# A change to a kernel

A Trainium2 kernel in Tile. Each change is traced through the code before it is run; then its result is given, and at the end why.

## The inputs

From the reference program:

~~~python
D_MODEL = 1024
BATCH = 1
SEQ = 1024
DEPTH = 2
CTX_LEN = 256
GRID_W = 64
N_MIXERS = 3
MIXER_POOL = 0
MIXER_ATTN = 1
MIXER_RET = 2
POOL_WINDOWS = (2, 4, 8, 16)
POOL_GROUP = D_MODEL // 4
ATTN_HEADS = 8
ATTN_KV_HEADS = 2
ATTN_HEAD_DIM = D_MODEL // ATTN_HEADS
ATTN_GROUP = ATTN_HEADS // ATTN_KV_HEADS
Q_BLOCK = 128
ROPE_THETA = 10000.0
RET_HEADS = 4
RET_DK = D_MODEL // RET_HEADS
RET_DV = 2 * D_MODEL // RET_HEADS
RET_CHUNK = 128
D_FF = 2816
CONV_WIDTH = 3
EPS = 1e-6
kernel_name = 'hybrid_pool_gqa_retention_convffn_dit'
_drawn_inputs = setup_inputs
def setup_inputs(seed: int = 0) -> dict:
    key = jax.random.key(seed)
    ks = jax.random.split(key, 22)
    n_pool, n_attn, n_ret = _layer_counts()
    d = D_MODEL
    def nrm(k, shape):
        return jax.random.normal(k, shape, jnp.float32)
    def w(k, shape, fan_in, gain=1.0):
        return nrm(k, shape) * (gain * fan_in ** -0.5)
    def ones_noise(k, shape):
        return 1.0 + 0.05 * nrm(k, shape)
    decay_base = jnp.asarray(np.log(2.0 ** (5 + np.arange(RET_HEADS)) - 1.0).astype(np.float32))
    return {
        'x': nrm(ks[0], (BATCH, SEQ, d)),
        'c': nrm(ks[1], (BATCH, d)),
        'ctx': nrm(ks[2], (BATCH, CTX_LEN, d)),
        'c_ctx': nrm(ks[3], (d,)),
        'ada_w': w(ks[4], (DEPTH, d, 6 * d), d, 0.5),
        'ada_b': 0.01 * nrm(ks[5], (DEPTH, 6 * d)),
        'norm_w': ones_noise(ks[6], (DEPTH, 2, d)),
        'pool_w': w(ks[7], (n_pool, 4, POOL_GROUP, POOL_GROUP), POOL_GROUP),
        'pool_b': 0.01 * nrm(ks[8], (n_pool, d)),
        'pool_scale': ones_noise(ks[9], (n_pool, d)),
        'attn_w_qkv': w(ks[10], (n_attn, d, (ATTN_HEADS + 2 * ATTN_KV_HEADS) * ATTN_HEAD_DIM), d),
        'attn_q_gain': ones_noise(ks[11], (n_attn, ATTN_HEAD_DIM)),
        'attn_k_gain': ones_noise(ks[12], (n_attn, ATTN_HEAD_DIM)),
        'attn_w_o': w(ks[13], (n_attn, ATTN_HEADS * ATTN_HEAD_DIM, d), ATTN_HEADS * ATTN_HEAD_DIM),
        'ret_w_in': w(ks[14], (n_ret, d, 2 * RET_HEADS * RET_DK + 2 * RET_HEADS * RET_DV), d),
        'ret_decay_logit': decay_base[None, None, :] + 0.1 * nrm(ks[15], (n_ret, 2, RET_HEADS)),
        'ret_gn_w': ones_noise(ks[16], (n_ret, RET_HEADS * RET_DV)),
        'ret_w_out': w(ks[17], (n_ret, RET_HEADS * RET_DV, d), RET_HEADS * RET_DV),
        'ffn_w_up': w(ks[18], (DEPTH, d, 2 * D_FF), d),
        'ffn_conv_w': w(ks[19], (DEPTH, CONV_WIDTH, 2 * D_FF), CONV_WIDTH),
        'ffn_conv_b': 0.01 * nrm(ks[20], (DEPTH, 2 * D_FF)),
        'ffn_w_down': w(ks[21], (DEPTH, D_FF, d), D_FF),
    }
def setup_inputs(seed=0):
    import zlib
    import numpy as np
    out = dict(_drawn_inputs(seed))
    spreads = {}
    factors = {'ctx': 8.0,
     'c_ctx': 3.441,
     'ada_b': 3.839,
     'pool_b': 8.0,
     'pool_scale': 3.914,
     'attn_q_gain': 8.0,
     'attn_k_gain': 8.0,
     'ffn_conv_b': 8.0}
    for name, (base, spread) in spreads.items():
        noise = np.random.default_rng([zlib.crc32(name.encode()), seed]).standard_normal(out[name].shape)
        drawn = base * np.exp(spread * noise) if base else spread * noise
        out[name] = __import__('jax').numpy.asarray(drawn.astype(out[name].dtype))
    for name, factor in factors.items():
        out[name] = (out[name] * factor).astype(out[name].dtype)
    return out
~~~

## The kernel

This version passes the check below. Parts that the changes do not touch are left out, as marked.

~~~python
from contextlib import ExitStack
import numpy as np
import concourse.bass as bass
import concourse.tile as tile
from concourse import mybir
from concourse.masks import make_identity
from concourse._compat import with_exitstack
F32 = mybir.dt.float32
F32R = mybir.dt.float32r
AF = mybir.ActivationFunctionType
ALU = mybir.AluOpType
AX = mybir.AxisListType
PSUM = bass.MemoryType.PSUM
DRAM = bass.MemoryType.DRAM
P = 128
D = 1024
KT = D // P
LAT = 1024
CTX = 256
TOK = LAT + CTX
NT = TOK // P
NLT = LAT // P
DFF = 2816
NJ = DFF // P
HEADS = 8
KVH = 2
HD = 128
EPS = 1e-6
GRID_W = 64
ROPE_THETA = 10000.0
WINDOWS = (2, 4, 8, 16)
SEGS = ((0, LAT), (LAT, CTX))
HEAP = 216
TM = 176
CH0 = ((0, 512), (512, 512), (1024, 256))
BAND = sum(P + w - 1 for w in WINDOWS)
BOFF = [sum(P + v - 1 for v in WINDOWS[:g]) for g in range(4)]
EOFF = [sum(v // 2 for v in WINDOWS[:g]) for g in range(4)]
EOFF += [sum(v // 2 for v in WINDOWS) + sum(v // 2 - 1 for v in WINDOWS[:g]) for g in range(4)]
EDGE = sum(v - 1 for v in WINDOWS)
CH1 = ((0, 512), (512, 512))
def _rope_table():
    pos = np.arange(LAT)
    axis = HD // 2
    inv = np.float32(ROPE_THETA) ** (-np.arange(0, axis, 2, dtype=np.float32) / np.float32(axis))
    row = (pos // GRID_W).astype(np.float32)[:, None] * inv
    col = (pos % GRID_W).astype(np.float32)[:, None] * inv
    t = np.concatenate([np.cos(row), np.cos(col), np.sin(row), np.sin(col)], axis=1)
    return np.ascontiguousarray(t.astype(np.float32))
def _band_table():
# ... lines 51 to 55 left out
        def block(q, count):
            inside = (p >= q - h) & (p < q + h)
            return inside * (np.float32(1) / count.astype(np.float32)) - (p == q).astype(np.float32)
# ... lines 59 to 66 left out
def backbone(ctx: ExitStack, tc: tile.TileContext, io, out: bass.AP, dbg=None):
# ... lines 68 to 71 left out
    dram = ctx.enter_context(tc.tile_pool(name="dram", bufs=1, space=DRAM))
    x2_d = dram.tile([LAT, D], F32, name="x2_d")
    row_d = dram.tile([4, D], F32, name="row_d")
    nc.alloc_sbuf_tensor("arena", [P, HEAP * 256], F32)
    arena0 = nc.sbuf_base - HEAP * 1024
    cp = ctx.enter_context(tc.tile_pool(name="const", bufs=1))
    pp = ctx.enter_context(tc.tile_pool(name="psum", bufs=1, space=PSUM))
    ident = cp.tile([P, P], F32, name="ident")
    ones = cp.tile([P, 2, 32], F32, name="ones")
    c_t = cp.tile([P, KT, 32], F32, name="c_t")
    cols = cp.tile([P, 160], F32, name="cols")
    conv = [cp.tile([P, 4, 2 * NJ], F32, name=f"conv{l}") for l in range(2)]
    gain = cp.tile([P, 2, HD], F32, name="gain")
    mod = cp.tile([P, 2, 6, 2, KT], F32, name="mod")
    mixa = cp.tile([P, 2, KT], F32, name="mixa")
    mixb = cp.tile([P, 2, KT], F32, name="mixb")
    st = cp.tile([P, 4, 16], F32, name="st")
    hs = cp.tile([P, 4, 4, 8], F32, name="hs")
    stt = cp.tile([P, 8, 4], F32, name="stt")
    placed = {}
    psum = pp.tile([P, 8 * 512], F32, name="psum")
    def at(kb, *shape, r=False):
        n, o = int(np.prod(shape)), int(round(kb * 1024))
        key = o, n, r
        if key not in placed:
            placed[key] = nc.alloc_sbuf_tensor_at(
                f"a{o}_{n}{'r' if r else ''}", [P, n], F32R if r else F32, offset=arena0 + o).ap()
        v = placed[key]
        if len(shape) == 2:
            v = v.rearrange("p (a b) -> p a b", b=shape[1])
        elif len(shape) == 3:
            v = v.rearrange("p (a b c) -> p a b c", b=shape[1], c=shape[2])
        return v
    class Ring:
        def __init__(self, items):
            self.items, self.n = list(items), 0
        def __call__(self):
            self.n += 1
            return self.items[(self.n - 1) % len(self.items)]
    def bank(b):
        return psum[:, b * 512 : (b + 1) * 512]
    tm_lat, tm_ctx = at(TM, NLT, D), at(TM + 4 * NLT, NT - NLT, D)
    def tm(i, *cut):
        v = tm_lat[:, i] if i < NLT else tm_ctx[:, i - NLT]
        return v[:, cut[0] : cut[1]] if cut else v
    def tm_pair(i):
        return tm_lat[:, i : i + 2] if i < NLT else tm_ctx
    make_identity(nc, ident)
    nc.gpsimd.memset(ones, 0.0)
    for s in range(2):
        nc.gpsimd.memset(ones[:, s, s : s + 1], 1.0)
    nc.gpsimd.memset(c_t, 0.0)
    def split(hi, lo, src, lo_eng=None):
        nc.scalar.copy(hi, src)
        (lo_eng or nc.gpsimd).tensor_tensor(out=lo, in0=src, in1=hi.bitcast(F32), op=ALU.subtract)
    def mm3(ps, lh, ll, rh, rl, first, last):
        nc.tensor.matmul(ps, lh, rh, start=first, stop=False)
        nc.tensor.matmul(ps, lh, rl, start=False, stop=False)
        nc.tensor.matmul(ps, ll, rh, start=False, stop=last)
    def rstd_a(ss, n_mean, m, r):
        nc.vector.tensor_scalar(out=m, in0=ss, scalar1=1.0 / n_mean, scalar2=EPS, op0=ALU.mult, op1=ALU.add)
        nc.scalar.activation(r, m, AF.Sqrt)
    def rstd_b(m, r, t):
        nc.vector.reciprocal(r, r)
        nc.vector.scalar_tensor_tensor(out=t, in0=m, scalar=-0.5, in1=r, op0=ALU.mult, op1=ALU.mult)
        nc.vector.tensor_tensor(out=t, in0=t, in1=r, op=ALU.mult)
        nc.vector.scalar_tensor_tensor(out=r, in0=t, scalar=1.5, in1=r, op0=ALU.add, op1=ALU.mult)
    def rstd_from(ss, n_mean, m, r, t):
        rstd_a(ss, n_mean, m, r)
        rstd_b(m, r, t)
    todo = []
    def on(t, *fns):
        for fn in fns:
            todo.append((t, len(todo), fn))
    raw = Ring(at(160 + 4 * q, D) for q in range(4))
    dts = [(at(10 * k, TOK, r=True), at(10 * k + 5, TOK, r=True)) for k in range(KT)]
    pwl = [(at(o, 4, 2, 256, r=True), at(o + 8, 4, 2, 256, r=True)) for o in (88, 120)]
    pwr = at(144, 4, 2, 256)
    bands = [at(112 + 2.125 * v, BAND) for v in range(3)]
    scaled = [at(112 + 2.125 * (3 + i), BAND) for i in range(NT)]
    edges = at(139.75, EDGE)
    zero = at(152, 512, r=True)[0:1]
    ones_t, stage, rcc, r0 = (at(156 + 0.5 * q, P) for q in range(4))
    r1, rc = at(152, P), [at(152.5 + 0.5 * q, P) for q in range(4)]
    arow0, shrow = Ring(at(158 + q, 256) for q in range(2)), at(154.5, 256)
    mixrow = [at(80 + 4 * s, D) for s in range(2)]
    brow = [at(144 + 4 * s, D) for s in range(2)]
    xh2 = [at(o, D) for o in (104, 108, 112, 116, 96, 100, 136, 140, 148, 132)]
    ys = Ring(at(o, D) for o in (140, 136))
    one = Ring(bank(b) for b in range(7))
    nc.gpsimd.memset(ones_t, 1.0)
    for i in range(NT):
        src = x_in[i * P : (i + 1) * P] if i < NLT else ctx_in[(i - NLT) * P : (i - NLT + 1) * P]
# ... lines 165 to 170 left out
            nc.sync.dma_start(rcc[8:16], io["c_ctx"].rearrange("(k p) -> k p", p=P))
    def rows_load():
        nc.sync.dma_start(r0[0:48], ada_b_rows(io, 0))
        nc.sync.dma_start(r0[48:80], io["norm_w"].rearrange("l s (k p) -> (l s k) p", p=P))
        nc.sync.dma_start(r0[80:88], io["pool_b"].rearrange("l (k p) -> (l k) p", p=P))
        nc.sync.dma_start(r0[88:96], io["pool_scale"].rearrange("l (k p) -> (l k) p", p=P))
    def rows_load2():
        nc.sync.dma_start(r1[0:48], ada_b_rows(io, 1))
        for l in range(2):
            nc.sync.dma_start(rc[2 * l][0:88], io["ffn_conv_w"][l, 0:2].rearrange("t (k p) -> (t k) p", p=P))
            nc.sync.dma_start(rc[2 * l + 1][0:44], io["ffn_conv_w"][l, 2].rearrange("(k p) -> k p", p=P))
            nc.sync.dma_start(rc[2 * l + 1][44:88], io["ffn_conv_b"][l].rearrange("(k p) -> k p", p=P))
        nc.sync.dma_start(gain[:, 0], io["attn_q_gain"].partition_broadcast(P).rearrange("p a b -> p (a b)"))
        nc.sync.dma_start(gain[:, 1], io["attn_k_gain"].partition_broadcast(P).rearrange("p a b -> p (a b)"))
    loads, loaded, used = [], {}, set()
    units0 = (1, 2, 0, 4, 3, 5)
    tenant = {}
    def queue(key, kb, fn):
        loads.append((tenant.get(kb), fn))
        tenant[kb] = key
    def pump(key=None):
        used.add(key)
        while loads and loads[0][0] in used:
            loads.pop(0)[1]()
    def queue_ada(n, kb):
        def fn():
            u, k = units0[n // KT], n % KT
            loaded[n] = at(kb, D)
            nc.sync.dma_start(loaded[n], ada_w[0, k * P : (k + 1) * P, u * D : (u + 1) * D])
        queue(n, kb, fn)
    def pw_in():
        for g in range(4):
            nc.sync.dma_start(pwr[:, g], io["pool_w"][0, g].rearrange("(k p) c -> p k c", p=P))
    adab = [cols[:, 16:64], cols[:, 112:160]]
    normw = cols[:, 64:96].rearrange("p (l s k) -> p l s k", l=2, s=2)
    poolb = cols[:, 96:104]
    poolscale = cols[:, 104:112]
    def rows_in(src, a, b):
        pt, n = one(), b - a
        nc.tensor.transpose(pt[:, 0:n], src[0:n], ident[0:n, 0:n])
        nc.vector.tensor_copy(cols[:, a:b], pt[:, 0:n])
    def silu_c():
        nc.scalar.activation(c_t[:, :, 0], cols[:, 0:8], AF.Silu)
        nc.scalar.activation(c_t[:, :, 1], cols[:, 8:16], AF.Silu)
    def rows_in2():
        pt = bank(6)
        nc.tensor.transpose(pt[:, 0:48], r1[0:48], ident[0:48, 0:48])
        nc.vector.tensor_copy(cols[:, 112:160], pt[:, 0:48])
        for l in range(2):
            pt = bank(6)
            nc.tensor.transpose(pt[:, 0:88], rc[2 * l][0:88], ident[0:88, 0:88])
            nc.tensor.transpose(pt[:, 88:176], rc[2 * l + 1][0:88], ident[0:88, 0:88])
            nc.vector.tensor_copy(conv[l], pt[:, 0:176].rearrange("p (t k) -> p t k", t=4))
    def to_row(src, n, r, ps, stg):
        nc.tensor.transpose(ps[0 : n * KT, 0:P], src, ident)
        nc.vector.tensor_copy(stg[0 : n * KT], ps[0 : n * KT, 0:P])
        nc.sync.dma_start(row_d[r : r + n].rearrange("s (k p) -> (s k) p", p=P), stg[0 : n * KT])
    def row_in(dst, r):
        nc.sync.dma_start(dst, row_d[r : r + 1].partition_broadcast(P).rearrange("p a b -> p (a b)"))
    def ada_mm(n):
        wt, k, ps = loaded.pop(n), n % KT, bank(7)[:, 0:256]
        for j in range(4):
            nc.tensor.matmul(
                ps[32 * j : 32 * j + 32], c_t[:, k, :], wt[:, j * 256 : (j + 1) * 256],
                start=k == 0, stop=k == KT - 1, tile_position=(0, 32 * j))
        pump(n)
    def turned_rows(row, pt):
        for b in range(2):
            nc.tensor.transpose(pt[:, b * P : (b + 1) * P], row[:, b * P : (b + 1) * P], ident)
        return pt[:, 0:256].rearrange("p (b j r) -> p b j r", b=2, j=4)
    def ada_row():
        row = arow0()
        nc.vector.tensor_copy(row, bank(7)[:, 0:256])
        arows.append(row)
    arows = []
    def ada_turn(u, pt):
        ptv = turned_rows(arows.pop(), pt)
        bias = adab[0][:, u * 8 : u * 8 + 8].rearrange("p (j b) -> p b j", b=2)
        for s in range(2):
            nc.vector.tensor_tensor(
                out=mod[:, 0, u, s].rearrange("p (j b) -> p b j", b=2), in0=ptv[:, :, :, s], in1=bias, op=ALU.add)
    def scale_cols(l, sub, streams):
        for s in range(streams):
            m = mod[:, l, 3 * sub + 1, s]
            nc.vector.scalar_tensor_tensor(
                out=m, in0=m, scalar=1.0, in1=normw[:, l, sub], op0=ALU.add, op1=ALU.mult)
    ss, mm_, rs, tt_ = (st[:, q, 0:NT] for q in range(4))
    def square(i, out_, on_act):
        if on_act:
            nc.scalar.activation(out_, tm(i), AF.Square, accum_out=ss[:, i : i + 1])
        else:
            nc.vector.scalar_tensor_tensor(
                out=out_, in0=tm(i), scalar=1.0, in1=tm(i), op0=ALU.mult, op1=ALU.mult, accum_out=ss[:, i : i + 1])
    def rstd_of(a, b):
        rstd_from(ss[:, a:b], D, mm_[:, a:b], rs[:, a:b], tt_[:, a:b])
    def make_bands():
        nc.gpsimd.memset(ys.items[0][0:1], 0.0)
        nc.scalar.copy(zero, ys.items[0][0:1, 0:512])
        o = 0
        for v in (1, 2):
            nc.gpsimd.tensor_copy(bands[v], bands[0])
            for g, w in enumerate(WINDOWS):
                n = w // 2 if v == 1 else w // 2 - 1
                q = BOFF[g] + (w // 2 - 1 if v == 1 else P)
                if n:
                    nc.gpsimd.tensor_copy(bands[v][:, q : q + n], edges[:, o : o + n])
                o += n
    def scale_band(i):
        v = 1 if i in (0, NLT) else 2 if i in (NLT - 1, NT - 1) else 0
        nc.vector.tensor_scalar(out=scaled[i], in0=bands[v], scalar1=rs[:, i : i + 1], scalar2=1.0,
                                op0=ALU.mult, op1=ALU.mult)
    def window(kt, o, n):
        g = kt // 2
        w = WINDOWS[g]
        so, sn = next((a, m) for a, m in SEGS if a <= o < a + m)
        tiles = list(range(o // P, (o + n) // P))
        tiles += [i for i in (tiles[0] - 1, tiles[-1] + 1) if so <= i * P < so + sn]
        parts = []
        for i in tiles:
            first = i * P - w // 2 + 1
            a, b = max(first, o), min(i * P + P + w // 2, o + n)
            if a < b:
                parts.append((i, a, b, BOFF[g] - first))
        ps = one()
        nc.tensor.matmul(ps[:, 0:n], zero[:, 0:P], zero[:, 0:n], start=True, stop=False)
        for q, (i, a, b, sh) in enumerate(parts):
            nc.tensor.matmul(ps[:, a - o : b - o], tm(i, kt * P, (kt + 1) * P), scaled[i][:, a + sh : b + sh],
                             start=False, stop=q == len(parts) - 1)
        hi, lo = (d[:, o : o + n] for d in dts[kt])
        split(hi, lo, ps[:, 0:n], nc.vector)
    def fold_scale(s, kt):
        g, b = divmod(kt, 2)
        hi, lo, a = pwl[s][0][:, g, b], pwl[s][1][:, g, b], mod[:, 0, 1, s, kt : kt + 1]
        nc.scalar.activation(hi, pwr[:, g, b], AF.Copy, scale=a)
        nc.vector.scalar_tensor_tensor(out=lo, in0=pwr[:, g, b], scalar=a, in1=hi.bitcast(F32),
                                       op0=ALU.mult, op1=ALU.subtract)
    pairs = Ring(psum[:, q * D : (q + 1) * D] for q in range(2))
    def mix_cols():
        for s in range(2):
            nc.vector.tensor_tensor(out=mixa[:, s], in0=mod[:, 0, 2, s], in1=poolscale, op=ALU.mult)
    def mix(i):
        s = int(i >= NLT)
        ps = pairs()
        for g in range(4):
            for b in range(2):
                hi, lo = (d[:, i * P : (i + 1) * P] for d in dts[2 * g + b])
                mm3(ps[:, g * 256 : (g + 1) * 256], hi, lo, pwl[s][0][:, g, b], pwl[s][1][:, g, b], b == 0, b == 1)
        mixps[i] = ps
    mixps = {}
    def mix_out(i, eng):
        y = ys()
        nc.vector.tensor_tensor(out=y, in0=mixps.pop(i), in1=mixrow[int(i >= NLT)], op=ALU.mult)
        eng.tensor_tensor(out=tm(i), in0=tm(i), in1=y, op=ALU.add)
    zs = at(152, KT, 32)
    def shift_a():
        nc.gpsimd.memset(zs, 0.0)
        for s in range(2):
            sh = mod[:, 0, 0, s]
            for g, w in enumerate(WINDOWS):
                k2 = slice(2 * g, 2 * g + 2)
                nc.vector.tensor_scalar(out=zs[:, k2, s], in0=sh[:, k2], scalar1=float(w), scalar2=1.0 / w,
                                        op0=ALU.mult, op1=ALU.mult)
            nc.vector.tensor_tensor(out=zs[:, :, s], in0=zs[:, :, s], in1=sh, op=ALU.subtract)
    def shift_b(ps):
        for b in range(2):
            for g in range(4):
                nc.tensor.matmul(ps[32 * g : 32 * g + 32, 0:256], zs[:, 2 * g + b], pwr[:, g, b],
                                 start=b == 0, stop=b == 1, tile_position=(0, 32 * g))
        nc.vector.tensor_copy(shrow, ps[:, 0:256])
    def shift_c(ps):
        ptv = turned_rows(shrow, ps)
        for s in range(2):
            m = mixb[:, s].rearrange("p (g b) -> p b g", b=2)
            nc.vector.tensor_tensor(out=m, in0=ptv[:, :, :, s], in1=poolb.rearrange("p (g b) -> p b g", b=2), op=ALU.add)
            nc.vector.tensor_tensor(out=mixb[:, s], in0=mixb[:, s], in1=mixa[:, s], op=ALU.mult)
    def add_bias(i, eng):
        eng.tensor_tensor(out=tm(i), in0=tm(i), in1=brow[int(i >= NLT)], op=ALU.add)
    def square2(i):
        square(i, xh2[i], True)
    def norm2(i):
        nc.vector.tensor_scalar(out=xh2[i], in0=tm(i), scalar1=rs[:, i : i + 1], scalar2=None, op0=ALU.mult)
    def arrive(n):
        return 20.9 + 1.46 * n + 3 * (n > KT)
    raw_kb = (160, 164, 168, 172)
    tenant.update({kb: "windows" for kb in (112, 116)})
    slots = 2 * (raw_kb + (80, 84, 104, 108)) + 2 * (raw_kb + (104, 108, 112, 116)) + 2 * raw_kb
    for n in range(5 * KT):
        queue_ada(n, slots[n])
        if n == 7:
            queue("pw", None, pw_in)
    rows_load()
    on(8, lambda: rows_in(rcc, 0, 16), silu_c)
    on(9, make_bands)
    on(25, lambda: rows_in(r0, 16, 112))
    junk = Ring(at(64 + 4 * q, D) for q in range(4))
    for i in range(NT):
        on(5 + 1.46 * i, lambda i=i: square(i, junk(), i % 2 == 0))
    on(12.8, lambda: rstd_of(0, 5))
    on(20.5, lambda: rstd_of(5, NT))
    for i in range(NT):
        on(15 if i < 5 else 22.5, lambda i=i: scale_band(i))
    for kt in range(KT):
        on(15.8 + 1.4 * kt, lambda kt=kt: window(kt, 0, 512))
        on(28 + 1.8 * kt, lambda kt=kt: window(kt, 512, 512))
        on(42 + 0.8 * kt, lambda kt=kt: window(kt, LAT, CTX))
    on(49, lambda: pump("windows"))
    for n in range(5 * KT):
        on(arrive(n), lambda n=n: ada_mm(n))
    for q, u in enumerate(units0[:5]):
        t = arrive(KT * q + 7) + 0.1
        on(t, ada_row)
        on(t + 1.3, lambda u=u, q=q: ada_turn(u, bank(6)))
    on(arrive(7) + 1.5, lambda: scale_cols(0, 0, 2))
    for s in range(2):
        for kt in range(KT):
            on((33.5, 50)[s] + 0.4 * kt, lambda s=s, kt=kt: fold_scale(s, kt))
    t = arrive(15) + 1.5
    on(t, mix_cols, lambda: to_row(mixa, 2, 2, bank(6), stage), lambda: [row_in(mixrow[s], 2 + s) for s in range(2)])
    t = arrive(23) + 1.5
    on(t, shift_a)
    on(t + 2, lambda: shift_b(bank(6)))
    on(t + 4, lambda: shift_c(bank(6)))
    on(t + 6, lambda: to_row(mixb, 2, 0, bank(6), stage), lambda: [row_in(brow[s], s) for s in range(2)])
    on(t + 8, rows_load2)
    on(86, rows_in2)
    on(arrive(31) + 1.5, lambda: scale_cols(0, 1, 2))
    for n, i in enumerate((0, 1, 2, 3, 8, 9, 4, 5, 6, 7)):
        t = 48 + 3.5 * n
        on(t, lambda i=i: mix(i))
        t = max(t + 3, 53 + 2.4 * n)
        on(t, lambda i=i: mix_out(i, nc.gpsimd))
        t = max(t + 3.5, 70 + 1.2 * n)
        on(t, lambda i=i: add_bias(i, nc.vector))
        on(t + 2 if i < 4 else 87, lambda i=i: square2(i))
        if i < 4:
            on(77, lambda i=i: norm2(i))
    on(76.5, lambda: rstd_of(0, 4))
    h2 = {0: (at(0, KT, 512, r=True), at(16, KT, 512, r=True)),
          512: (at(32, KT, 512, r=True), at(48, KT, 512, r=True)),
          LAT: (at(64, KT, CTX, r=True), at(72, KT, CTX, r=True))}
    hfr = Ring(at(152 + 2 * q, 512) for q in range(4))
    last = NJ - 1
    T3 = 0.648
    def ps_up(half, o, n):
        a = half * LAT + o if o < LAT else 2 * LAT + half * CTX + o - LAT
        return psum[:, a : a + n]
    class Ffn:
        def __init__(self, l, h, chunks, segs, raws, wups, wdns, ctx_fold, g_slots, cs, smalls):
            self.l, self.h, self.chunks, self.segs = l, h, chunks, segs
            self.T = sum(n for _, n in chunks)
            self.raws, self.wups, self.wdns, self.ctx_fold = raws, wups, wdns, ctx_fold
            self.g_slots, self.cs, self.small = g_slots, cs, smalls
            self.w_up = io["ffn_w_up"][l].rearrange("(k p) f -> p k f", p=P)
            self.raw, self.wd, self.g, self.c = {}, {}, {}, {}
            self.all_steps = [(half, o, n, k) for half in range(2) for o, n in chunks for k in range(KT)]
        def load(self, j, part, slot=None):
            wt = self.raws() if slot is None else slot
            if part < 2:
                c = part * DFF + j * P
                nc.sync.dma_start(wt.rearrange("p (k f) -> p k f", k=KT), self.w_up[:, :, c : c + P])
            else:
                nc.sync.dma_start(wt, io["ffn_w_down"][self.l, j * P : (j + 1) * P])
            self.raw[j, part] = wt
        def split_up(self, j, half):
            split(*self.wups[half], self.raw.pop((j, half)).rearrange("p (k f) -> p k f", k=KT))
        def fold(self, j):
            wt = self.raw[j, 2]
            if self.ctx_fold is not None:
                nc.gpsimd.tensor_tensor(out=self.ctx_fold, in0=wt, in1=self.g2[1], op=ALU.mult)
            nc.gpsimd.tensor_tensor(out=wt, in0=wt, in1=self.g2[0], op=ALU.mult)
        def split_down(self, j, slot=None):
            sl = slot or self.wdns()
            split(*sl[0], self.raw.pop((j, 2)))
            if self.ctx_fold is not None:
                split(*sl[1], self.ctx_fold)
            self.wd[j] = sl
        def up(self, half, o, n, k):
            hh, hlo = self.h[o]
            wh, wl = self.wups[half]
            mm3(ps_up(half, o, n), wh[:, k], wl[:, k], hh[:, k], hlo[:, k], k == 0, k == KT - 1)
        def unit(self, j, i, half):
            gh, gl = self.g[j]
            wh, wl = self.wd[j][int(i >= NLT)]
            ps = self.small()
            c = half * 512
            mm3(ps, gh[:, i * P : (i + 1) * P], gl[:, i * P : (i + 1) * P], wh[:, c : c + 512], wl[:, c : c + 512],
                True, True)
            y = tm(i, c, c + 512)
            nc.vector.tensor_tensor(out=y, in0=y, in1=ps, op=ALU.add)
        def ident(self, j, half, a, b):
            cv, f = conv[self.l], half * NJ + j
            nc.scalar.activation(self.cs[half][:, a:b], ps_up(half, a, b - a), AF.Identity,
                                 scale=cv[:, 1, f : f + 1], bias=cv[:, 3, f : f + 1])
        def taps(self, j, half, a, b):
            cv, f = conv[self.l], half * NJ + j
            so, sn = next((o, n) for o, n in self.segs if o <= a < o + n)
            c = self.cs[half]
            def tap(t, lo, hi, d):
                nc.vector.scalar_tensor_tensor(
                    out=c[:, lo:hi], in0=ps_up(half, lo + d, hi - lo), scalar=cv[:, t, f : f + 1],
                    in1=c[:, lo:hi], op0=ALU.mult, op1=ALU.add)
            return [lambda: tap(0, max(a, so + 1), b, -1), lambda: tap(2, a, min(b, so + sn - 1), 1)]
        def silu(self, a, b):
            nc.scalar.activation(self.cs[0][:, a:b], self.cs[0][:, a:b], AF.Silu)
        def gate(self, j, a, b):
            c0, c1 = (c[:, a:b] for c in self.cs)
            nc.vector.tensor_tensor(out=c0, in0=c0, in1=c1, op=ALU.mult)
            gh, gl = self.g[j]
            split(gh[:, a:b], gl[:, a:b], c0, nc.vector)
        def conv_all(self, j, half):
            for so, sn in self.segs:
                self.ident(j, half, so, so + sn)
            return [op for so, sn in self.segs for op in self.taps(j, half, so, so + sn)]
        def conv_b(self, j, single):
            ops = self.conv_all(j, 1)
            if single and j + 1 < last:
                self.split_down(j)
            for op in ops:
                op()
            self.g[j] = self.g_slots()
            self.gate(j, 0, self.T)
        def units_of(self, j, first=()):
            tiles = list(first) + [i for i in range(self.T // P) if i not in first]
            return [(j, i, half) for i in tiles for half in range(2)]
        def block(self, j, steps, acts, units, lag):
            done = 0
            for si, s in enumerate(steps):
                self.up(*s)
                for a in acts.get(si, ()):
                    a()
                want = len(units) * max(0, si + 1 - lag) // (len(steps) - lag)
                while done < want:
                    self.unit(*units[done])
                    done += 1
        def steady(self, j, steps, units, lag, pops, side, single):
            n = len(steps)
            mid = n // 2
            acts = {}
            def add(si, fn):
                acts.setdefault(si, []).append(fn)
            add(0, lambda: self.load(j + 1, 0))
            if j:
                add(6, lambda: self.split_up(j, 1))
            add(mid, lambda: [self.load(j + 1, p) for p in (1, 2)])
            add(mid + 2, lambda: self.fold(j))
            if not single:
                add(mid + 5, lambda: self.split_down(j))
            used = 1 + max(si for si, st_ in enumerate(steps) if st_[0] == 0)
            add(max(mid + 8, used), lambda: self.split_up(j + 1, 0))
            def conv_a():
                ops = self.conv_all(j, 0)
                gap = max(1, (n - mid - 4) // (len(ops) + 1))
                for q, op in enumerate(ops):
                    add(mid + 1 + gap * (q + 1), op)
                add(mid + 2 + gap * len(ops), lambda: self.silu(0, self.T))
            if j:
                add(mid - 1, conv_a)
            for p in pops:
                add(p, lambda: side and side.pop(0)())
            self.block(j, steps, acts, units, lag)
            if not j:
                for op in self.conv_all(j, 0):
                    op()
                self.silu(0, self.T)
            self.conv_b(j, single)
    def hl(kb, *shape):
        n = int(np.prod(shape)) / 256
        return at(kb, *shape, r=True), at(kb + n, *shape, r=True)
    f0 = Ffn(0, h2, CH0, SEGS, raw, (hl(80, KT, P), hl(88, KT, P)), Ring([(hl(96, D), hl(104, D))]), at(156, D),
             Ring([hl(112, TOK)]), (at(122, TOK), at(127, TOK)), Ring(bank(b) for b in (5, 6, 7)))
    def play(pe, acts):
        acts = sorted(acts, key=lambda a: a[0])
        t = n = 0
        for dur, fn in pe:
            while n < len(acts) and acts[n][0] <= t + 1e-6:
                acts[n][1]()
                n += 1
            fn()
            t += dur
        for _, fn in acts[n:]:
            fn()
    def span(pe):
        return sum(d for d, _ in pe)
    def ups(f, half, o):
        n = next(n for a, n in f.chunks if a == o)
        return [(T3 * n / 512, lambda k=k: f.up(half, o, n, k)) for k in range(KT)]
    def unit_items(f, us):
        return [(T3, lambda u=u: f.unit(*u)) for u in us]
    def zip_items(a, b):
        return [x for p in zip(a, b) for x in p]
    def conv_acts(f, j, half, a, b, t):
        tp_ = f.taps(j, half, a, b)
        r = [(t, lambda: f.ident(j, half, a, b)), (t + 0.7, tp_[0]), (t + 1.3, tp_[1])]
        if half == 0:
            r.append((t + 2.0, lambda: f.silu(a, b)))
        return r
    co, ce = LAT, 511
    f0.g[0] = f0.g_slots()
    def queue_ffn(j, part, kb):
        queue((j, part, 0), kb, lambda: f0.load(j, part, at(kb, D)))
# ... lines 571 to 578 left out
    def split_first(part):
        f0.split_up(0, part)
        pump((0, part, 0))
# ... lines 582 to 588 left out
    turn_no = [0]
    def turn_h2(o, n, kt, banks):
        pt = banks()
        a = o // P
        for q in range(n // P):
            nc.tensor.transpose(pt[:, q * P : (q + 1) * P], xh2[a + q][:, kt * P : (kt + 1) * P], ident)
        s = 0 if o < LAT else 1
        sc, sh = mod[:, 0, 4, s, kt : kt + 1], mod[:, 0, 3, s, kt : kt + 1]
        hi, lo = (h[:, kt] for h in h2[o])
        f = hfr()[:, 0:n]
        nc.vector.tensor_scalar(out=f, in0=pt[:, 0:n], scalar1=sc, scalar2=sh, op0=ALU.mult, op1=ALU.add)
# ... lines 600 to 603 left out
    def ada_last(k):
        ada_mm(5 * KT + k)
        if k == KT - 1:
            ada_row()
            ada_turn(5, bank(7)[:, 256:512])
            to_row(mod[:, 0, 5], 2, 0, bank(7), stage)
            for s in range(2):
                row_in(g2rows[s], s)
    tp = Ring(bank(b) for b in (5, 6, 7))
    g2rows = [at(148 + 4 * s, D) for s in range(2)]
    f0.g2 = g2rows
    ctx.enter_context(tc.manual_schedule())
    t3, t2 = Ring(bank(b) for b in (5, 6, 3)), Ring(bank(b) for b in (5, 6))
    turns = [(0.44, lambda kt=kt, o=o: turn_h2(o, 512, kt, t3)) for o in (0, 512) for kt in range(KT)]
    turns += [(0.22, lambda kt=kt: turn_h2(co, CTX, kt, t2)) for kt in range(KT)]
    ada5 = [(0.5, lambda k=k: ada_last(k)) for k in range(KT)]
    order = ups(f0, 0, 0) + ups(f0, 1, 0) + ups(f0, 0, 512) + ups(f0, 0, co) + ups(f0, 1, 512) + ups(f0, 1, co)
# ... lines 621 to 627 left out
    acts += conv_acts(f0, 0, 0, 0, ce, 12) + conv_acts(f0, 0, 1, 0, ce, 21)
    acts += conv_acts(f0, 0, 0, ce, LAT, 29) + conv_acts(f0, 0, 0, co, TOK, 33)
    acts += [(33, lambda: f0.split_up(1, 0)), (35, lambda: f0.fold(0)), (37, lambda: f0.split_down(0))]
    acts += conv_acts(f0, 0, 1, ce, LAT, 38) + conv_acts(f0, 0, 1, co, TOK, 41)
    acts += [(41.5, lambda: f0.gate(0, 0, LAT)), (43.5, lambda: f0.gate(0, LAT, TOK))]
    play(pe, acts)
    rows = {2: 2, 5: 3}
# ... lines 635 to 638 left out
    def ada_load(n):
        if n < len(ada_list):
            u, k = ada_list[n]
            nc.sync.dma_start(arow[n % 2], ada_w[1, k * P : (k + 1) * P, u * D : (u + 1) * D])
# ... lines 643 to 648 left out
            def op(s=s, acc=acc):
                cc, wt = c_t[:, k, s : s + 1], arow[n % 2]
                if k == 0:
                    nc.vector.tensor_scalar(out=acc, in0=wt, scalar1=cc, scalar2=None, op0=ALU.mult)
                else:
                    nc.vector.scalar_tensor_tensor(out=acc, in0=wt, scalar=cc, in1=acc, op0=ALU.mult, op1=ALU.add)
                if s == streams - 1:
                    ada_load(n + 2)
# ... lines 657 to 660 left out
    def ada_reduce(u, streams):
# ... lines 662 to 664 left out
        def add_up():
            ps = f0.small()[:, 0:256]
            for s, acc in enumerate(av):
                for j in range(4):
                    nc.tensor.matmul(
                        ps[32 * j : 32 * j + 32], ones[:, s], acc[:, j * 256 : (j + 1) * 256],
                        start=s == 0, stop=s == streams - 1, tile_position=(0, 32 * j))
            nc.vector.tensor_copy(row, ps)
        def turn():
            pt = f0.small()
            for b in range(2):
                nc.tensor.transpose(pt[:, b * P : (b + 1) * P], row[:, b * P : (b + 1) * P], ident)
            ptv = pt[:, 0:256].rearrange("p (b j r) -> p b j r", b=2, j=4)
            for s in range(streams):
                nc.vector.tensor_tensor(out=mod[:, 1, u, s].rearrange("p (j b) -> p b j", b=2), in0=ptv[:, :, :, s],
                                        in1=bias, op=ALU.add)
            if u in (1, 4):
                scale_cols(1, u // 3, streams)
        ops = [add_up, turn]
        if u in rows:
            ops.append(lambda: to_row(mod[:, 1, u, 0], 1, rows[u], f0.small(), av[0][:, 256 : 256 + P]))
        return ops
    for n in range(len(ada_list)):
# ... lines 688 to 690 left out
    for j in range(1, last):
        f0.steady(j, f0.all_steps, f0.units_of(j - 1), 15, (10, 13, 17, 20, 23, 46), side, True)
    assert not side
    NQKV = (HEADS + 2 * KVH) * HD
    w_qkv = io["attn_w_qkv"][0].rearrange("(k p) f -> p k f", p=P)
    wq = {2: hl(0, KT, 512), 0: hl(32, KT, 512), 1: (at(80, KT, 512, r=True), at(64, KT, 512, r=True))}
    h1s = [hl(148, KT, P), hl(96, KT, P)]
    xh_, xf_ = at(104, D), at(108, D)
    kth, ktl = hl(112, KVH, TOK)
    NH = HEADS + KVH
# ... lines 701 to 705 left out
    def wq_load(cg, q):
        wt = raw().rearrange("p (k f) -> p k f", k=2)
        nc.sync.dma_start(wt, w_qkv[:, 2 * q : 2 * q + 2, cg * 512 : (cg + 1) * 512])
        wraws[cg, q] = wt
    def wq_split(cg, q, eng=None):
        hi, lo = (w[:, 2 * q : 2 * q + 2] for w in wq[cg])
        split(hi, lo, wraws.pop((cg, q)), eng)
    def stream(i):
        return int(i >= NLT)
    def norm_a(i, xh):
        nc.scalar.activation(xh, tm(i), AF.Square, accum_out=st[:, 0, i : i + 1])
        rstd_a(st[:, 0, i : i + 1], D, st[:, 1, i : i + 1], st[:, 2, i : i + 1])
    def norm_b(i, xh):
        rstd_b(st[:, 1, i : i + 1], st[:, 2, i : i + 1], st[:, 3, i : i + 1])
        nc.scalar.activation(xh, tm(i), AF.Copy, scale=st[:, 2, i : i + 1])
    def turn_tile(i, l, sub, xh, f, hi, lo, banks, on_act=False):
        s = stream(i)
        for hf in range(2):
            pt = banks()
            for q in range(4):
                nc.tensor.transpose(pt[:, q * P : (q + 1) * P], xh[:, (4 * hf + q) * P : (4 * hf + q + 1) * P], ident)
            for q in range(4):
                kt = 4 * hf + q
                o, sc, sh = (f[:, kt * P : (kt + 1) * P], mod[:, l, 3 * sub + 1, s, kt : kt + 1],
                             mod[:, l, 3 * sub, s, kt : kt + 1])
                if on_act:
                    nc.scalar.activation(o, pt[:, q * P : (q + 1) * P], AF.Identity, scale=sc, bias=sh)
# ... lines 733 to 736 left out
    def prep_a(i):
        if i < NLT:
            nc.sync.dma_start(x2_d[i * P : (i + 1) * P], tm(i))
        if dbg is not None:
            nc.sync.dma_start(dbg[1, i * P : (i + 1) * P], tm(i))
        norm_a(i, xh_)
    def rope_in(i):
        nc.sync.dma_start(css[i % 2].rearrange("p a b -> p (a b)"), io["rope"][i * P : (i + 1) * P])
    def prep_s(i):
        norm_b(i, xh_)
    def prep_b(i, on_act=False):
        turn_tile(i, 1, 0, xh_, xf_, *h1s[i % 2], tp, on_act)
    mmb = Ring(bank(b) for b in (4, 0, 1, 2, 3))
    def project(i, cg, bank_=None):
        hh, hlo = h1s[i % 2]
# ... lines 752 to 754 left out
        def mm(k):
            if not k:
                ps.append(mmb() if bank_ is None else bank_)
            mm3(ps[0], hh[:, k], hlo[:, k], wh[:, k], wl[:, k], k == 0, k == KT - 1)
        def evac():
            if cg < 2:
                nc.scalar.copy(qk[:, 4 * cg : 4 * cg + 4].rearrange("p h d -> p (h d)"), ps[0])
            else:
                nc.scalar.copy(qk[:, HEADS:NH].rearrange("p h d -> p (h d)"), ps[0][:, 0:256])
                nc.scalar.copy(vlat[:, i] if i < NLT else vc[:, i - NLT], ps[0][:, 256:512])
        return [(T3, lambda k=k: mm(k)) for k in range(KT)] + [(0, evac)]
    def shape_qk(i, which, part):
# ... lines 767 to 777 left out
        if part == 1:
            rstd_b(h_[:, 1], h_[:, 2], h_[:, 3])
            nc.vector.tensor_tensor(out=qv, in0=qv, in1=h_[:, 2, :, None].broadcast_to([P, nh, HD]), op=ALU.mult)
        eng = nc.gpsimd if which == "q" else nc.vector
        if part == 1:
            eng.tensor_tensor(out=qv, in0=qv, in1=gain[:, int(which == "k"), None].broadcast_to([P, nh, HD]),
                              op=ALU.mult)
            return
# ... lines 786 to 788 left out
        x1b, x2b = q4[:, :, :, 0], q4[:, :, :, 1]
        cosv, sinv = (css[i % 2][:, e, None].broadcast_to([P, nh, 64]).rearrange("p h (a d) -> p h a d", a=2)
                      for e in range(2))
        tv = tmp.rearrange("p h d -> p (h d)").rearrange("p (e h a d) -> p e h a d", e=2, a=2, d=32)
# ... lines 793 to 798 left out
    def turn_q(i, banks):
        for hf in range(2):
            pt = banks()
            for q in range(4):
                nc.tensor.transpose(pt[:, q * P : (q + 1) * P], qks[i % 2][:, 4 * hf + q], ident)
            nc.scalar.copy(tm(i, hf * 512, (hf + 1) * 512), pt)
    def turn_k(i):
        pt = tp()
        for q in range(KVH):
            nc.tensor.transpose(pt[:, q * P : (q + 1) * P], qks[i % 2][:, HEADS + q], ident)
        kv_ = pt[:, 0 : KVH * P].rearrange("p (h t) -> p h t", h=KVH)
        split(kth[:, :, i * P : (i + 1) * P], ktl[:, :, i * P : (i + 1) * P], kv_, nc.vector)
# ... lines 811 to 814 left out
    def shape_acts(i, which, *times):
        n = 3 if i < NLT else 2
        return [(t, lambda p=p: shape_qk(i, which, p)) for p, t in enumerate(times[:n])]
    pe = (ups(f0, 0, co) + ups(f0, 0, 0) + ups(f0, 1, co)
          + zip_items(ups(f0, 1, 0), unit_items(f0, u20[0:4] + u21[0:4]))
          + zip_items(ups(f0, 0, 512), unit_items(f0, u20[4:12]))
          + zip_items(ups(f0, 1, 512), unit_items(f0, u20[12:20])))
    acts = (conv_acts(f0, last, 0, co, co + CTX, 3.5) + conv_acts(f0, last, 0, 0, ce, 8.2)
            + conv_acts(f0, last, 1, co, co + CTX, 10.4) + [(12.2, lambda: f0.gate(last, co, co + CTX))]
            + conv_acts(f0, last, 1, 0, ce, 20.9) + [(23.5, lambda: f0.gate(last, 0, ce))]
            + conv_acts(f0, last, 0, ce, LAT, 31.2))
    acts += [(0, lambda: f0.split_up(last, 1)), (0.5, lambda: f0.split_down(last - 1)),
             (1, lambda: f0.fold(last)), (8, lambda: f0.split_down(last, (hl(132, D), hl(140, D))))]
    acts += [(t, lambda q=q: wq_load(2, q)) for q, t in enumerate((0.6, 1.1, 3, 9))]
    acts += [(t, lambda q=q: wq_split(2, q)) for q, t in enumerate((20.9, 22, 24.5, 26.5))]
    acts += [(t, lambda q=q: wq_load(0, q)) for q, t in enumerate((27, 29, 31, 33))]
    acts += [(19.5, lambda: prep_a(8)), (22.6, lambda: prep_s(8)), (25, lambda: prep_b(8, True))]
    play(pe, acts)
    pe = (unit_items(f0, u21[4:10]) + [(0.9, lambda: prep_b(9, True))] + project(8, 2) + unit_items(f0, u21[10:16])
          + [(0.9, lambda: prep_b(0))] + unit_items(f0, u21[16:20]) + project(9, 2) + [(0.2, lambda: turn_k(8))])
    acts = conv_acts(f0, last, 1, ce, LAT, 0) + [(2.2, lambda: f0.gate(last, ce, LAT))]
    acts += [(0.1, lambda: prep_a(9)), (2.6, lambda: prep_s(9)), (5.5, lambda: prep_a(0)), (8, lambda: prep_s(0))]
    acts += [(t, lambda q=q: wq_split(0, q)) for q, t in enumerate((0.5, 1.5, 7, 8.5))]
# ... lines 838 to 871 left out
    NHG = HEADS // KVH
    NU = NLT * KVH
    vh, vl = hl(0, NT, KVH * HD)
    probs = [at(o, TOK) for o in (20, 25, 148, 104, 153, 96, 142, TM + 32, 137)]
    qsp = [(at(30, NHG, P, r=True), at(109, NHG, P, r=True)), (at(TM + 37, NHG, P, r=True), at(101, NHG, P, r=True))]
    qsp1 = hl(32, NHG, P)
    pts = Ring(hl(o, 512) for o in (160, 164, 168, 172))
    ptb = Ring(bank(b) for b in (5, 6))
    woh, wol = hl(32, KT, D)
    woraw = Ring([at(132, D)])
    def q_split(u):
        i, kv = divmod(u, KVH)
        qh, ql = qsp1 if u == 1 else qsp[u % 2]
        split(qh, ql, tm(i, kv * 512, (kv + 1) * 512).rearrange("p (h t) -> p h t", h=NHG))
    def score(u, h):
        i, kv = divmod(u, KVH)
        qh, ql = qsp1 if u == 1 else qsp[u % 2]
        par = h % 2
        parts = ((0, 512), (512, 512), (1024, 256)) if par == 0 else ((256, 512), (768, 512), (0, 256))
        if not u:
            parts = sorted(parts, key=lambda c: (c[0] < LAT <= c[0] + c[1], c[0]))
        for o, n in parts:
            mm3(psum[:, par * TOK + o : par * TOK + o + n], qh[:, h], ql[:, h],
                kth[:, kv, o : o + n], ktl[:, kv, o : o + n], True, True)
    def soft_max(u, h):
        par = h % 2
        pb, s_ = probs[(4 * u + h) % len(probs)], stt[:, 4 * (u % 2) + h]
        nc.vector.tensor_scalar(out=pb, in0=psum[:, par * TOK : (par + 1) * TOK], scalar1=-1.0, scalar2=None,
                                op0=ALU.mult, op1=ALU.min, accum_out=s_[:, 0:1])
    def soft_exp(u, h):
        pb, s_ = probs[(4 * u + h) % len(probs)], stt[:, 4 * (u % 2) + h]
        nc.scalar.activation(pb, pb, AF.Exp, scale=-1.0, bias=s_[:, 0:1], accum_out=s_[:, 1:2])
    def soft_div(u, h):
        pb, s_ = probs[(4 * u + h) % len(probs)], stt[:, 4 * (u % 2) + h]
        nc.vector.reciprocal(s_[:, 2:3], s_[:, 1:2])
        nc.gpsimd.tensor_scalar(out=pb, in0=pb, scalar1=s_[:, 2:3], scalar2=1.0, op0=ALU.mult, op1=ALU.mult)
    turned = {}
    def turn_p(n):
        u, k = divmod(n, NT)
        pt = ptb()
        for h in range(NHG):
            nc.tensor.transpose(pt[:, h * P : (h + 1) * P], probs[(4 * u + h) % len(probs)][:, k * P : (k + 1) * P], ident)
        turned[n] = pts()
        split(*turned[n], pt, nc.vector)
    def pv(n):
        u, k = divmod(n, NT)
        i, kv = divmod(u, KVH)
        ph, pl = turned.pop(n)
        mm3(bank(7), vh[:, k, kv * HD : (kv + 1) * HD], vl[:, k, kv * HD : (kv + 1) * HD], ph, pl, k == 0, k == NT - 1)
        if k == NT - 1:
            nc.scalar.copy(tm(i, kv * 512, (kv + 1) * 512), bank(7))
    wos = {}
    def wo_load(k):
        wos[k] = woraw()
        nc.sync.dma_start(wos[k], io["attn_w_o"][0, k * P : (k + 1) * P])
    def wo_split(k):
        split(woh[:, k], wol[:, k], wos.pop(k))
    def v_split(a, b, src):
        split(vh[:, a:b], vl[:, a:b], src, nc.vector)
    LOOK = 3
    TS, TT = 2.5 * T3, 0.44
    pe = ([(TS, lambda h=h: score(0, h)) for h in range(NHG)] + project(NLT - 1, 1, bank(7)) + [(0.9, lambda: turn_q(NLT - 2, ptb))]
          + [(TS, lambda: score(1, 0))] + [(TT, lambda n=n: turn_p(n)) for n in range(LOOK)])
    acts = []
# ... lines 936 to 944 left out
    NTOT = NU * NT
# ... lines 946 to 976 left out
    for i in range(NLT if dbg is not None else 0):
        nc.sync.dma_start(dbg[3, i * P : (i + 1) * P], tm(i))
    h3 = {0: (at(112, KT, 512, r=True), at(0, KT, 512, r=True)), 512: (at(16, KT, 512, r=True), at(152, KT, 512, r=True))}
    osp = [hl(96, KT, P), hl(140, KT, P)]
    grow, g2r = at(104, D), at(128, D)
    xr = at(148, D)
    xh_, xf_ = at(132, D), at(136, D)
    row_in(grow, 2)
    row_in(g2r, 3)
    raw1 = Ring([at(168, D)])
    f1 = Ffn(1, h3, CH1, SEGS[:1], raw1, ((at(172, KT, P, r=True), at(108, KT, P, r=True)), hl(TM + 32, KT, P)),
             Ring([(hl(32, D),), (hl(40, D),)]), None, Ring([hl(48, LAT)]), (at(56, LAT), at(60, LAT)),
             Ring(bank(b) for b in (4, 5, 6, 7)))
    f1.g2 = (g2r,)
    mmb = Ring(bank(b) for b in (0, 1, 2, 3))
    tp = Ring(bank(b) for b in (4, 5, 6, 7))
    def out_split(i):
        split(*osp[i % 2], tm(i).rearrange("p (h t) -> p h t", h=KT))
    def out_half(i, half):
        oh, ol = osp[i % 2]
        ps = mmb()
        c = half * 512
        for k in range(KT):
            mm3(ps, oh[:, k], ol[:, k], woh[:, k, c : c + 512], wol[:, k, c : c + 512], k == 0, k == KT - 1)
        v = tm(i, c, c + 512)
        nc.vector.tensor_tensor(out=v, in0=ps, in1=grow[:, c : c + 512], op=ALU.mult)
        nc.vector.tensor_tensor(out=v, in0=v, in1=xr[:, c : c + 512], op=ALU.add)
    def turn3(i):
        hi, lo = (h[:, :, (i % 4) * P : (i % 4 + 1) * P] for h in h3[i // 4 * 512])
        turn_tile(i, 1, 1, xh_, xf_, hi, lo, tp)
    def xr_load(i):
        nc.sync.dma_start(xr, x2_d[i * P : (i + 1) * P])
# ... lines 1009 to 1038 left out
    f1.split_down(last)
    f1.g[last] = hl(64, LAT)
    u20, u21 = f1.units_of(last - 1), f1.units_of(last)
    pe = (ups(f1, 0, 0) + ups(f1, 1, 0)[0:4] + zip_items(ups(f1, 1, 0)[4:8], unit_items(f1, u20[0:4]))
          + ups(f1, 0, 512)[0:2] + zip_items(ups(f1, 0, 512)[2:8], unit_items(f1, u20[4:10]))
          + ups(f1, 1, 512)[0:2] + zip_items(ups(f1, 1, 512)[2:8], unit_items(f1, u20[10:16])))
    acts = (conv_acts(f1, last, 0, 0, ce, 5.3) + conv_acts(f1, last, 1, 0, ce, 13) + [(15.4, lambda: f1.gate(last, 0, ce))]
            + conv_acts(f1, last, 0, ce, LAT, 22.1))
    play(pe, acts)
    acts = conv_acts(f1, last, 1, ce, LAT, 0) + [(2.2, lambda: f1.gate(last, ce, LAT))]
    pe = []
    for n, item in enumerate(unit_items(f1, u21)):
# ... lines 1051 to 1055 left out
def ada_b_rows(io, l):
    return io["ada_b"][l].rearrange("(k p) -> k p", p=P)
_INS = ["x", "c", "ctx", "c_ctx", "ada_w", "ada_b", "norm_w", "pool_w", "pool_b", "pool_scale",
        "attn_w_qkv", "attn_q_gain", "attn_k_gain", "attn_w_o",
        "ffn_w_up", "ffn_conv_w", "ffn_conv_b", "ffn_w_down"]
def kernel(**inputs):
# ... lines 1062 to 1068 left out
    for name, a in given.items():
        arrays[f"in_{name}_dram"] = a
        io[name] = nc.dram_tensor(f"in_{name}_dram", a.shape, mybir.dt.from_np(a.dtype), kind="ExternalInput").ap()
    out = nc.dram_tensor("out_0_dram", (1, LAT, D), F32, kind="ExternalOutput").ap()
    with tile.TileContext(nc, schedule_with_timeline_sim=True) as tc:
        backbone(tc, io, out)
    r = run_bass_kernel_spmd(nc, [arrays], core_ids=[0])
    return r.results[0]["out_0_dram"]
~~~

## The check

Each version is built for the chip and then run in the instruction-level simulator with its race detector on. The run must end, and the outputs must be finite and agree with the reference within bounds. A version can fail by a data race, a semaphore race, a deadlock, NaN or inf, wrong values, a read of memory that it has not written, or a refusal by the build. The simulator fills memory that was never written with NaN and refuses most reads of bytes that still belong to an earlier tile. Tile gives a tile its slot at its first write; tiles of one tag take their slots in the order in which the code first writes them, while other ready work may be reordered; a deadlock over slots is found when the kernel is built.

## Change 1, to the kernel above

~~~diff
--- before.py
+++ after.py
@@ -308,6 +308,14 @@
     def mix_cols():
         for s in range(2):
             nc.vector.tensor_tensor(out=mixa[:, s], in0=mod[:, 0, 2, s], in1=poolscale, op=ALU.mult)
+    def spread(dst, col):
+        y = ys()
+        nc.vector.tensor_tensor(
+            out=y.rearrange("p (k c) -> p k c", k=KT), in0=ident[:, None].broadcast_to([P, KT, P]),
+            in1=col[:, :, None].broadcast_to([P, KT, P]), op=ALU.mult)
+        for c, b in ((0, 4), (512, 5)):
+            nc.tensor.matmul(bank(b), ones_t, y[:, c : c + 512], start=True, stop=True)
+            nc.scalar.copy(dst[:, c : c + 512], bank(b))
     def mix(i):
         s = int(i >= NLT)
         ps = pairs()
@@ -372,7 +380,7 @@
     for kt in range(KT):
         on(15.8 + 1.4 * kt, lambda kt=kt: window(kt, 0, 512))
         on(28 + 1.8 * kt, lambda kt=kt: window(kt, 512, 512))
-        on(42 + 0.8 * kt, lambda kt=kt: window(kt, LAT, CTX))
+        on(41 + 0.7 * kt, lambda kt=kt: window(kt, LAT, CTX))
     on(49, lambda: pump("windows"))
     for n in range(5 * KT):
         on(arrive(n), lambda n=n: ada_mm(n))
@@ -385,12 +393,12 @@
         for kt in range(KT):
             on((33.5, 50)[s] + 0.4 * kt, lambda s=s, kt=kt: fold_scale(s, kt))
     t = arrive(15) + 1.5
-    on(t, mix_cols, lambda: to_row(mixa, 2, 2, bank(6), stage), lambda: [row_in(mixrow[s], 2 + s) for s in range(2)])
+    on(t, mix_cols, *(lambda s=s: spread(mixrow[s], mixa[:, s]) for s in range(2)))
     t = arrive(23) + 1.5
     on(t, shift_a)
     on(t + 2, lambda: shift_b(bank(6)))
     on(t + 4, lambda: shift_c(bank(6)))
-    on(t + 6, lambda: to_row(mixb, 2, 0, bank(6), stage), lambda: [row_in(brow[s], s) for s in range(2)])
+    on(t + 6, *(lambda s=s: spread(brow[s], mixb[:, s]) for s in range(2)))
     on(t + 8, rows_load2)
     on(86, rows_in2)
     on(arrive(31) + 1.5, lambda: scale_cols(0, 1, 2))
~~~

### Trace

1. The hunks in order.
 - Hunk 1 adds `spread(dst, col)`. It takes a `ys()` slot (140 or 136 KiB), reads `ident`, `col` and `ones_t`, writes banks 4 and 5, and writes `dst` with ScalarE copies.
 - Hunk 2 moves `window(kt, LAT, CTX)` from 42 + 0.8·kt to 41 + 0.7·kt.
 - Hunk 3 replaces `to_row`/`row_in` through `row_d[2:4]` with two spreads into `mixrow`. It also replaces the pair through `row_d[0:2]` with two spreads into `brow`.

2. Arithmetic of `spread`. `y` viewed as [128, 8, 128] holds y[p,k,c] = ident[p,c]·col[p,k]. The matmul is lhsT.T @ rhs with `ones_t` all 1, so every output row m holds the sum over p of y[p,k,c], which is col[c,k]. Column k·128 + c of `dst` then holds col[c,k].
 The old path wrote `row_d` through `(k p)` from a transposed [16,128] block, so its element k·128 + p was col[p,k]. The layout agrees. For c = 0 the columns 0..511 (k = 0..3) go to bank 4. For c = 512, k = 4..7 go to bank 5. Each output is 512 fp32, exactly one bank.

3. Feature order of the sources. `mixa[:, s]` is [P, KT] with kt = 2g + b. `mixb` is written through `"p (g b) -> p b g"` and is then multiplied as a whole [P, KT] block. Feature kt·128 + p is the order in which `mix` fills `ps[:, g*256...]`, so the rows multiply the right columns.

4. Who writes `ones_t`? It is `at(156, P)`, bytes 156 to 156.5 KiB, filled by `nc.gpsimd.memset(ones_t, 1.0)` before the loads. Does anything overwrite it before the last spread?
 - `zero` is 152–154, `zs` 152–153, and `r1` and `rc` 152–154.5.
 - `shrow` is 154.5–155.5, `stage` 156.5–157, and `rcc` and `r0` 157–158.
 - `arow0` is 158–160, and `raw` begins at 160.
 - `hfr` and the FFN fold at 156 are used only after the todo list.
 The ones survive both pairs of spreads.

5. Times. `arrive(15)` = 20.9 + 21.9 + 3 = 45.8, so the first pair is at 47.3. `ada_turn` for unit 2 (q = 1) is at 45.8 + 0.1 + 1.3 = 47.2, so `mod[:,0,2]` is written before `mix_cols`. `arrive(23)` = 57.48, t = 58.98, and the `brow` pair is at 64.98. `shift_c` is at 62.98, which writes both streams of `mixb` first.

6. Does the `ys` slot overlap live data at 47.3? `make_bands` only touches `ys.items` without advancing the ring, so the first call gives 140–144 and the second 136–140.
 `BAND` = 512 + 26 = 538 floats = 2152 bytes. `scaled[8]` starts at 112 + 2.125·11 = 135.375 and ends near 137.48. `scaled[9]` is 137.5–139.6. `edges` is at 139.75. So the second spread overwrites `scaled[8]`, `scaled[9]` and `edges`.
 Their readers:
 - `edges` is read in `make_bands` at 9.
 - `scaled[8..9]` are read by `window(kt, LAT, CTX)`, whose parts are tiles 8 and 9.

7. Window times after hunk 2: kt = 0 at 41, kt = 4 at 43.8, kt = 7 at 45.9. All precede 47.3 in the code's order. With the old 42 + 0.8·7 = 47.6 the last trip would have been traced after the overwrite. Now the write of `y` follows every read in trace order, and the dependency tracking holds that WAR edge. This is the place the retiming closes.

8. Does the earlier window meet its own inputs? `scale_band(8)` and `scale_band(9)` are at 22.5, and the `(512, 512)` windows end at 40.6. The outputs `dts[kt]` columns 1024..1279 are below 80 KiB and are first read by `mix(8)` at n = 4, which is 62. Bands for the LAT segment are finished too, since its windows are at or before 40.6.

9. The other end of `ys`. The slot 140–144 borders `pwr` at 144–152 and does not touch it. The slot 136–140 borders `pwl[1]` low, 128–136. At 64.98 the ring is shared with `mix_out` (53, 55.4, ...). Each `mix_out` call writes and reads its y within one call, and so does `spread`. An advance by two extra slots therefore leaves no y pending across calls. `xh2[6]` = 136 and `xh2[7]` = 140 are first written by `square2` at 87.

10. Destinations. `mixrow` is 80–88. Ada tiles sit in 80 and 84 for n = 4, 5, 12 and 13, and `ada_mm(13)` is at 42.88, before 47.3. Its first reader is `mix_out(0)` at 53. `brow` is 144–152 and overlaps `pwr`. Readers of `pwr` are `fold_scale` (last at 52.8) and `shift_b` at 60.98, both before 64.98. `add_bias` begins at 70. Both halves 0..511 and 512..1023 of every row are written on all 128 partitions.

11. PSUM. `one` rotates over banks 0..6, but its last printed todo user is the window at 45.9. `pairs` covers banks 0–3, bank 6 serves the turns and shifts, and bank 7 serves `ada_mm`. Banks 4 and 5 hold only spread data at 47.3 and 64.98.
 Spread s = 1 writes bank 4 after the ScalarE copy of s = 0 reads it. That is a WAR on one tensor in one bank, which the bank-level tracking serializes. `start=True` clears bits in its own bank only (the Trainium skill, PSUM page), and no accumulation group is open in 4 or 5.

12. Legality. The multiply runs on VectorE with two SBUF inputs, both starting at partition 0. `ident[:, None]` broadcasts the middle dim, the kind of view `gain[:, e, None]` also forms. `col[:, :, None]` is [P, 8, 1]. The matmul has fp32 on both sides and writes fp32. ScalarE reads PSUM and writes SBUF at 4 bytes, which the PSUM page permits.

13. Values. `ident` is 0 or 1 and the sum has one nonzero term, so the result is the column value. `mixa` and `mixb` are finite, so 0·col adds no NaN.

14. The removed path. Do later readers of `row_d` still have a writer? `row_in(g2rows[s], s)` follows `to_row(mod[:, 0, 5], 2, 0, ...)`. `row_in(grow, 2)` and `row_in(g2r, 3)` follow the `rows` entries {2: 2, 5: 3}, whose `to_row` is in the printed tail of `ada_reduce`. Nothing left depends on the removed writes.

15. Lambdas. `*(lambda s=s: ...)` binds s by default argument, so the calls run with 0 and 1 in order after `mix_cols` at equal t, by the `len(todo)` index.

16. Weighing. The riskiest access is the y of spread s = 1 at 136–140 KiB over `scaled[8]` and `scaled[9]`. `on(41 + 0.7 * kt, ...)` closes it by ending at 45.9, before 47.3. No fault was found in layout, banks or lifetimes, so the forecast is a pass, with some room left for the lines left out.

Verdict before the run: it passes the check (chance of passing: 90 in 100).

### Result

The version passed the check.

## Why change 1 passed

A near version read memory that it had not written, or went out of bounds:

~~~text
RuntimeError: Attempt to read data for sbuf tensor a138624_538_125 (id: 58) accessed memory that's potentially conflicting with
  - a139264_1024_151 (line 97, id: 84)
~~~

From that version to this one:

~~~diff
--- before.py
+++ after.py
@@ -381,5 +381,5 @@
         on(15.8 + 1.4 * kt, lambda kt=kt: window(kt, 0, 512))
         on(28 + 1.8 * kt, lambda kt=kt: window(kt, 512, 512))
-        on(42 + 0.8 * kt, lambda kt=kt: window(kt, LAT, CTX))
+        on(41 + 0.7 * kt, lambda kt=kt: window(kt, LAT, CTX))
     on(49, lambda: pump("windows"))
     for n in range(5 * KT):
~~~

The row spread needs two `ys()` slots. The second is `at(136, D)`, bytes 139264 to 143360. That range covers the tail of `scaled[8]`, which starts at byte 138624 and runs 538 floats (2152 bytes) to 140776, and all of `scaled[9]`. Only `window(kt, LAT, CTX)` still reads these bands by then. In the todo list the spreads stand at `arrive(15) + 1.5` = 47.3. `on(41 + 0.7 * kt, ...)` puts the last window, kt = 7, at 45.9, so every read is written before the overwrite, and the later write waits for them.

The near version had `on(42 + 0.8 * kt, ...)`. Its kt = 6 window is at 46.8, but kt = 7 is at 47.6, after the spreads. Its message names exactly this pair: a read of `a138624_538_125`, which is `scaled[8]`, conflicting with `a139264_1024_151`, which is the 136 KiB slot. The rule is read from the message together with the one-line repair: once a later placed tensor has been written over the bytes, most reads under the old name are refused. Both byte ranges come from the code.

The other new overlaps also hold: `mixrow` is written after `ada_mm(13)` at 42.88, and `brow` at 64.98 after `shift_b` at 60.98 has read `pwr`.

On a chip. No chip run of this version is shown, and a pass in the simulator leaves that open.

The trace in hindsight. The forecast was right, and steps 6 and 7 decided it: they found the overlap of the second `ys` slot with `scaled[8]` and `scaled[9]`, and computed that the old time 47.6 fell after 47.3. The near version's message confirms that pair. The offsets, 538 floats, and the times 45.9, 47.3, 57.48 and 64.98 recount correctly. Step 12 misquotes: "`gain[:, e, None]` also forms"; the printed views are `gain[:, int(which == "k"), None]` and `css[i % 2][:, e, None]`. The point about a broadcast middle dimension stands. The pass settles that the build accepts the two broadcast operands, that banks 4 and 5 are free for the spreads, and that the write-after-read across two overlapping placed names was ordered in the checked run.

To carry over. When a helper takes extra slots of a ring placed over other buffers in a time-sorted todo list, convert every overlapping placement to bytes. Compare the last trip of each old reader's time formula with the new writer's time.
